# A change to a kernel

A Trainium2 kernel in raw Bass. Each change is traced through the code before it is run; then its result is given, and at the end why.

## The inputs

From the reference program:

~~~python
D_MODEL = 1024
BATCH = 1
SEQ = 512
DEPTH = 1
MEM_LEN = 256
ATT_W = D_MODEL // 2
ATT_HD = 64
ATT_HEADS = ATT_W // ATT_HD
DILATED = ((128, 1), (512, 4), (2048, 16))
BLK = 128
ML_W = D_MODEL // 2
ML_HEADS = 4
ML_HD = ML_W // ML_HEADS
CHUNK = 128
CONV_K = 4
MIX_W = ATT_W + ML_W
SPLITS = [ATT_W, 2 * ATT_W, 3 * ATT_W, 3 * ATT_W + 2 * ML_W, 3 * ATT_W + 3 * ML_W, 3 * ATT_W + 4 * ML_W]
W_IN = 3 * ATT_W + 4 * ML_W + 2 * ML_HEADS
XA_HEADS = 4
XA_HD = D_MODEL // XA_HEADS
D_FF = ((8 * D_MODEL // 3 + 255) // 256) * 256
REL_BUCKETS = 32
REL_MAX_DIST = 2048
ALPHA = (2 * DEPTH) ** 0.25
BETA = (8 * DEPTH) ** -0.25
LN_EPS = 1e-5
NEG = -1e30
kernel_name = 'hymba_dilated_mlstm_macaron_deepnorm'
_drawn_inputs = setup_inputs
def setup_inputs(seed: int = 0) -> dict:
    key = jax.random.key(seed)
    ks = jax.random.split(key, 20)
    f32 = jnp.float32
    nrm = lambda k, shape, scale: jax.random.normal(k, shape, f32) * scale
    return {
        'x': nrm(ks[0], (BATCH, SEQ, D_MODEL), 1.0),
        'mem': nrm(ks[1], (BATCH, MEM_LEN, D_MODEL), 1.0),
        'rel_bias': nrm(ks[2], (REL_BUCKETS, ATT_HEADS), 0.1),
        'ln_g': 1.0 + nrm(ks[3], (DEPTH, 4, D_MODEL), 0.02),
        'ln_b': nrm(ks[4], (DEPTH, 4, D_MODEL), 0.02),
        'ffn_w_gate': nrm(ks[5], (DEPTH, 2, D_MODEL, D_FF), D_MODEL ** -0.5),
        'ffn_w_up': nrm(ks[6], (DEPTH, 2, D_MODEL, D_FF), D_MODEL ** -0.5),
        'ffn_w_down': nrm(ks[7], (DEPTH, 2, D_FF, D_MODEL), BETA * D_FF ** -0.5),
        'w_in': nrm(ks[8], (DEPTH, D_MODEL, W_IN), D_MODEL ** -0.5),
        'conv_w': nrm(ks[9], (DEPTH, CONV_K, 2 * ML_W), CONV_K ** -0.5),
        'conv_b': nrm(ks[10], (DEPTH, 2 * ML_W), 0.02),
        'ig_bias': nrm(ks[11], (DEPTH, ML_HEADS), 0.1),
        'fg_bias': jnp.linspace(3.0, 6.0, ML_HEADS, dtype=f32)[None] + nrm(ks[12], (DEPTH, ML_HEADS), 0.1),
        'ml_norm_g': 1.0 + nrm(ks[13], (DEPTH, ML_W), 0.02),
        'w_out': nrm(ks[14], (DEPTH, MIX_W, D_MODEL), BETA * MIX_W ** -0.5),
        'xq_w': nrm(ks[15], (DEPTH, D_MODEL, D_MODEL), D_MODEL ** -0.5),
        'xkv_w': nrm(ks[16], (DEPTH, D_MODEL, 2 * D_MODEL), D_MODEL ** -0.5),
        'xo_w': nrm(ks[17], (DEPTH, D_MODEL, D_MODEL), BETA * D_MODEL ** -0.5),
    }
def setup_inputs(seed=0):
    import zlib
    import numpy as np
    out = dict(_drawn_inputs(seed))
    spreads = {}
    factors = {'rel_bias': 8.0, 'conv_b': 8.0, 'ig_bias': 8.0, 'ml_norm_g': 8.0}
    for name, (base, spread) in spreads.items():
        noise = np.random.default_rng([zlib.crc32(name.encode()), seed]).standard_normal(out[name].shape)
        drawn = base * np.exp(spread * noise) if base else spread * noise
        out[name] = __import__('jax').numpy.asarray(drawn.astype(out[name].dtype))
    for name, factor in factors.items():
        out[name] = (out[name] * factor).astype(out[name].dtype)
    return out
~~~

## The kernel

This version passes the check below. Parts that the changes do not touch are left out, as marked.

~~~python
import math
from contextlib import ExitStack
import concourse.bass as bass
from concourse import mybir
F32 = mybir.dt.float32
F32R = mybir.dt.float32r
ALU = mybir.AluOpType
ACT = mybir.ActivationFunctionType
AXX = mybir.AxisListType.X
P = 128
LN_EPS = 1e-5
ALPHA = 2 ** 0.25
RAW = 3
SPL = 6
# ... lines 15 to 23 left out
        self.eng, self.sem, self.base, self.k = eng, sem, 0, 0
# ... lines 25 to 36 left out
def macaron_layer(nc, x, mem_cols, ln_g, ln_b, units, gate_cols, ig_bias, fg_bias, ml_g,
                  bias_by_key, lnm, conv_cols, g_rows, out):
    S, D = x.shape[1], x.shape[2]
    KT = D // P
# ... lines 41 to 43 left out
    AH = bias_by_key.shape[0]
    AW = D // 2
    HD = AW // AH
    PAIRS = AH // 2
    MH = ig_bias.shape[1]
    MW = D // 2
    XH = 4
    XSCALE = (D // XH) ** -0.5
    CK = conv_cols.shape[1] // KT - 1
    GW = 32 + MH
    NA = AH * NB
    NX = XH * NB
    assert (S, D, MB, MW // MH, KT, HD, CK) == (512, 1024, 2, P, 8, 64, 4)
    assert FT % 3 == 1 and (FT - TAIL) % SPL == 0 and SPL == 2 * RAW
    U_F1 = KT - 4
    U_VA = U_F1 + 3 * FT
    U_QK = U_VA + 4
    U_C0 = U_QK + 2 * PAIRS
    U_VM = U_C0 + 2
    U_C1 = U_VM + 4
    U_OM = U_C1 + 2
    U_C2 = U_OM + 4
    U_XK = U_C2 + 4
    U_WO = U_XK + KT
    U_XV = U_WO + KT
    U_XQ = U_XV + KT
    U_XO = U_XQ + KT
    U_F2 = U_XO + KT
    U_END = U_F2 + 3 * FT
# ... lines 73 to 78 stand in the diff
    G_C0 = G_QK + 2 * PAIRS
    G_VM = G_C0 + 2
    G_C1 = G_VM + NB
    G_OM = G_C1 + 2
    G_C2 = G_OM + NB
    G_CONV = [G_C0, G_C0 + 1, G_C1, G_C1 + 1, G_C2, G_C2 + 1, G_C2 + 2, G_C2 + 3]
    def evacuated(g):
        return g + 1 if g < G_QK else g + 1 - 2 * PAIRS
    ctx = ExitStack()
    with ctx:
        KB = 1024
        start = -(-nc.sbuf_base // 64) * 64
        size = (nc.sbuf_usable_end - start) // 64 * 64 - 64
        ctx.enter_context(nc.sbuf_tensor("slab", [P, (size + start - nc.sbuf_base) // 4], F32))
        cursor = [start]
        def at(name, shape, offset, dt=F32):
            return nc.alloc_sbuf_tensor_at(name, shape, dt, offset=offset)
        def sb(name, shape, dt=F32):
            n = 4
            for s in shape[1:]:
                n *= s
            t = at(name, shape, cursor[0], dt)
            cursor[0] += -(-n // 32) * 32
            assert cursor[0] <= start + size, "SBUF is full"
            return t
        xn = sb("xn", [P, NB, D])
        whi = [sb(f"whi{s}", [P, D], F32R) for s in range(SPL)]
        wlo = [sb(f"wlo{s}", [P, D], F32R) for s in range(SPL)]
        raw = [sb(f"raw{s}", [P, D]) for s in range(RAW)]
# ... lines 108 to 112 left out
        nmax = sb("nmax", [P, NA])
        rsum = sb("rsum", [P, NA])
        rinv = sb("rinv", [P, NA])
# ... lines 116 to 145 left out
        xth = [at("xth0", [P, KT, S], ar, F32R), at("xth1", [P, KT, S], ar + 32 * KB, F32R),
               at("xth2", [P, KT, S], ar, F32R), at("xth3", [P, KT, S], XTF[1], F32R)]
        xtl = [at("xtl0", [P, KT, S], ar + 16 * KB, F32R), at("xtl1", [P, KT, S], ar + 48 * KB, F32R),
# ... lines 149 to 179 left out
        ps = [ctx.enter_context(nc.psum_tensor(f"ps{b}", [P, 512], F32)) for b in range(8)]
        def sem(name):
            return ctx.enter_context(nc.semaphore(name))
        x_in = [sem(f"x_in{b}") for b in range(NB)]
        raw_in = [sem(f"raw_in{s}") for s in range(RAW)]
        wb_in = [sem(f"wb_in{s}") for s in range(2)]
        small_in = sem("small_in")
        mem_in = sem("mem_in")
        gb_in = sem("gb_in")
        wb_ready = sem("wb_ready")
        row_out = sem("row_out")
        pool_ok = sem("pool_ok")
        pool_step = sem("pool_step")
        hi_done = sem("hi_done")
        lo_done = sem("lo_done")
        unit_used = sem("unit_used")
        hhi_done = sem("hhi_done")
        hlo_done = sem("hlo_done")
        wg_hi_done = sem("wg_hi_done")
        wg_done = sem("wg_done")
        eg_ready = sem("eg_ready")
        h_done = sem("h_done")
        grp_done = sem("grp_done")
        acc_done = sem("acc_done")
        mean_done = sem("mean_done")
        rstd_done = sem("rstd_done")
        ln_done = sem("ln_done")
        out_ready = sem("out_ready")
# ... lines 208 to 213 stand in the diff
        kl_zeroed = sem("kl_zeroed")
        grow_ready = sem("grow_ready")
        f_ready = sem("f_ready")
        ig_done = sem("ig_done")
        fabs_done = sem("fabs_done")
        flog_done = sem("flog_done")
        rows_done = sem("rows_done")
        g_out = sem("g_out")
        gsp_in = sem("gsp_in")
        gcol_ready = sem("gcol_ready")
        acol_done = sem("acol_done")
        emin_done = sem("emin_done")
        lg_ready = sem("lg_ready")
        lg_done = sem("lg_done")
        nmax_done = sem("nmax_done")
        p_done = sem("p_done")
        tr_done = sem("tr_done")
        pt_done = sem("pt_done")
        pv_done = sem("pv_done")
        o_done = sem("o_done")
        ot_done = sem("ot_done")
        mt_ev = sem("mt_ev")
        conv_y = sem("conv_y")
        conv_tanh_done = sem("conv_tanh_done")
        conv_out = sem("conv_out")
        om_done = sem("om_done")
        gdiag_done = sem("gdiag_done")
        e_done = sem("e_done")
# ... lines 242 to 264 left out
        def _(sp):
            def load(c, i=None):
                if i is not None or c >= RAW:
                    sp.wait_ge(lo_done, lin(c - RAW + 1, SPL, i))
                src = units[c] if i is None else units[bass.ds(c + i * SPL, 1)].rearrange("a p c -> (a p) c")
                sp.dma_start(raw[c % RAW][:, :], src).then_inc(raw_in[c % RAW], 16)
# ... lines 271 to 275 left out
            for b in range(NB):
                for h in range(2):
                    c = slice(h * 512, h * 512 + 512)
# ... lines 279 to 282 left out
        def _(pool):
# ... lines 284 to 302 left out
            pool.wait_ge(unit_used, U_VA)
            pool.wait_ge(pool_ok, 2)
            for s in range(2):
                for e in range(2):
                    other = slice(HD - e * HD, P - e * HD)
# ... lines 308 to 326 left out
            pool.wait_ge(lg_done, NA)
            pool.dma_start(gsp[:, :, :], g_rows.partition_broadcast(P)).then_inc(gsp_in, 16)
            pool.wait_ge(gsp_in, 16)
            pool.wait_ge(tr_done, NA)
# ... lines 331 to 333 left out
            pool.wait_ge(pv_done, NA)
# ... lines 335 to 341 left out
        def _(pe):
            mm = nc.tensor.matmul
            def need(u, i=None):
                pe.wait_ge(lo_done, lin(u + 1, SPL, i))
            def three(dst, lh, ll, rh, rl, start, stop):
                mm(dst, lh, rh, start=start, stop=False)
                mm(dst, lh, rl, start=False, stop=False)
                return mm(dst, ll, rh, start=False, stop=stop)
            def cols_part(u, dst, xh, xl, k0, k1, rows=slice(None), used=True):
                s = u % SPL
                for k in range(k0, k1):
                    last = three(dst, whi[s][:, k * P:(k + 1) * P], wlo[s][:, k * P:(k + 1) * P],
                                 xh[:, k, rows], xl[:, k, rows], k == 0, k == KT - 1)
                if k1 == KT and used:
                    last.then_inc(unit_used, 1)
            def transpose_rows(n, b):
                pe.wait_ge(ln_done, NB * (n - 1) + b + 1)
                for k in range(KT):
                    last = nc.tensor.transpose(ps[2 * b + k // 4][:, (k % 4) * P:(k % 4 + 1) * P],
                                               xn[:, b, k * P:(k + 1) * P], ident[:, :])
                last.then_inc(xtr_done, 1)
            def ffn_up(n):
                u0, xh, xl = U_FFN[n], xth[3 * n], xtl[3 * n]
                def tile(f, i=None):
                    bank = 2 * (f % 3)
                    if i is not None or n or f >= 3:
                        pe.wait_ge(h_done, lin(FT * n + f - 2, 3, i))
                    need(u0 + 2 * f, i)
                    cols_part(u0 + 2 * f, ps[bank][:, :], xh, xl, 0, KT)
# ... lines 371 to 382 stand in the diff
                        pe.wait_ge(xlo_done, NB * 2 + 2 * half + 2)
                        rows = slice(half * 256, half * 256 + 256)
                        for u in range(4):
                            if half == 0:
                                need(u0 + u)
                            cols_part(u0 + u, ps[u][:, rows], xh, xl, 0, KT, rows, half == 1)
                            if half == 0 and u in (1, 2):
                                transpose_rows(3 * n, u + 1)
                tile(2)
                with pe.Fori(1, FT // 3) as i:
                    for f in range(3):
                        tile(f, i)
                tile(FT - 1)
            def product(n, k, b, start, stop, halves=(0, 1)):
                u0, nk, h0 = DOWN[n]
                u, s = u0 + k, (h0 + k) % SPL
                for half in halves:
                    c = slice(half * 512, half * 512 + 512)
                    last = three(ps[2 * b + half][:, :], hhi[s][:, b * P:(b + 1) * P],
                                 hlo[s][:, b * P:(b + 1) * P], whi[u % SPL][:, c], wlo[u % SPL][:, c],
                                 start, stop)
                return last
            def need_both(n, k, i=None):
                need(DOWN[n][0] + k, i)
                pe.wait_ge(hlo_done, lin(DOWN[n][2] + k + 1, SPL, i))
            def open_block(n, b, k0=0, k1=TAIL, used=False):
                for k in range(k0, k1):
                    if b == 3:
                        need_both(n, k)
                    last = product(n, k, b, k == 0, False)
                    if used:
                        last.then_inc(unit_used, 1)
            def down(n, order, first):
                nk = DOWN[n][1]
                def k_tile(k, i=None):
# ... lines 418 to 423 left out
                    last.then_inc(unit_used, 1)
# ... lines 425 to 434 left out
                for b in range(NB):
                    for half in range(2):
                        end = b == NB - 1 and half == 1
                        for k in range(nk - TAIL, nk):
                            if b == 0 and half == 0:
                                need_both(n, k)
                            last = product(n, k, b, False, k == nk - 1, (half,))
                            if end:
                                last.then_inc(unit_used, 1)
                        if not end:
                            last.then_inc(acc_done, 1)
                    if n < 3 and b in (1, 2):
                        transpose_rows(n + 1, b - 1)
            def rows_block(u0, b, dst, xh, xl):
                for t in range(4):
                    if b == 0:
                        need(u0 + t)
                    s = (u0 + t) % SPL
                    for kk in range(2):
                        k = 2 * t + kk
                        last = three(dst, xh[:, k, b * P:(b + 1) * P], xl[:, k, b * P:(b + 1) * P],
                                     whi[s][:, kk * 512:(kk + 1) * 512], wlo[s][:, kk * 512:(kk + 1) * 512],
                                     k == 0, k == KT - 1)
                    if b == NB - 1:
                        last.then_inc(unit_used, 1)
                if b < NB - 1:
                    last.then_inc(grp_done, 1)
            def warm(count):
# ... lines 463 to 469 stand in the diff
            for b in range(NB):
                if b in (1, 2):
                    transpose_rows(1, b + 1)
                pe.wait_ge(xlo_done, b + 1)
                rows_block(U_VA, b, ps[2 * b][:, :], xh, xl)
            pe.wait_ge(wg_done, 1)
            for k in range(KT):
                last = three(ps[1][0:GW, :], wg_hi[:, k, :], wg_lo[:, k, :], xh[:, k, :], xl[:, k, :], k == 0, k == KT - 1)
            last.then_inc(grow_ready, 1)
            def bank_free(g):
                p, t = divmod(g - 2 - G_QK, 2)
                if g < G_QK + 2:
                    pe.wait_ge(pj_ev, NB)
                elif p < PAIRS:
                    pe.wait_ge(head_hi_done, 6 * p + (2, 6)[t])
                    pe.wait_ge(head_lo_done, 4 * p + (2, 4)[t])
                else:
                    pe.wait_ge(pj_ev, evacuated(g - 2))
            def project(u, g, k0=0, k1=KT):
                if k0 == 0:
                    need(u)
                    bank_free(g)
                cols_part(u, ps[6 + g % 2][:, :], xh, xl, k0, k1)
            project(U_QK, G_QK)
            project(U_QK + 1, G_QK + 1)
            def gate_columns():
                pe.wait_ge(rows_done, 1)
# ... lines 497 to 501 left out
            def logits(n):
                h, i = divmod(n, NB)
                p, e = divmod(h, 2)
                if i == 0:
                    pe.wait_ge(head_hi_done, 6 * p + 4 + 2 * e)
                    pe.wait_ge(head_lo_done, 4 * p + 3 + e)
                if n == 0:
                    pe.wait_ge(kl_zeroed, 4)
                if n == 1:
                    pe.wait_ge(ig_done, 1)
                if n >= 2:
                    pe.wait_ge(lg_done, n - 1)
                w = (i + 1) * P
                q = qs[p % 2][e][:, i * P:w]
                mm(ps[n % 2][:, 0:w], q, kh[p % 2][e][:, 0:w], start=True, stop=False)
                mm(ps[n % 2][:, 0:w], q, kl[p % 2][e][:, 0:w], start=False, stop=True).then_inc(lg_ready, 1)
# ... lines 518 to 523 left out
                for j in range(n % NB + 1):
                    last = nc.tensor.transpose(ps[2 + n % 2][:, j * P:(j + 1) * P],
                                               lg[n % 3][:, j * P:(j + 1) * P], ident[:, :])
                last.then_inc(tr_done, 1)
            def values(n):
                h, i = divmod(n, NB)
                pe.wait_ge(pt_done, n + 1)
                if n == 1:
                    pe.wait_ge(acol_done, 1)
                    pe.wait_ge(emin_done, 1)
                if n >= 2:
                    pe.wait_ge(o_done, n - 1)
                for j in range(i + 1):
                    last = mm(ps[4 + n % 2][:, 0:HD], pt[n % PTS][:, j * P:(j + 1) * P],
                              va[:, j, h * HD:(h + 1) * HD], start=j == 0, stop=j == i)
                last.then_inc(pv_done, 1)
            def transpose_o(t):
                if t < PAIRS:
                    pe.wait_ge(o_done, 2 * NB * (t + 1))
                    pe.wait_ge(pt_done, min(8 * t + 10, NA))
                else:
                    pe.wait_ge(hn_done, t - PAIRS + 1)
                if t:
                    pe.wait_ge(mt_ev, t)
                o = ob[t % 2 if t < PAIRS else t - PAIRS]
                for i in range(NB):
                    last = nc.tensor.transpose(ps[3][:, i * P:(i + 1) * P], o[:, i, :], ident[:, :])
                last.then_inc(ot_done, 1)
# ... lines 552 to 575 stand in the diff
            for b in range(3):
                attention(NA + b)
                rows_group(U_VM, G_VM, b)
            transpose_o(PAIRS - 1)
            rows_group(U_VM, G_VM, 3)
            def kq(h, j):
                s = NB * h + j
                if j == 0:
                    pe.wait_ge(conv_out, 2 * h + 2)
                if s < 2:
                    pe.wait_ge(lg_done, NA)
                else:
                    pe.wait_ge(st_done, s - 1)
                mm(ps[j % 2][:, 0:S - j * P], qk[(2 * h + 1) % 4][:, j * P:(j + 1) * P],
                   qk[(2 * h) % 4][:, j * P:S], start=True, stop=True).then_inc(kq_done, 1)
            def numerators(h):
                pe.wait_ge(st_done, NB * (h + 1))
                if h == 0:
                    pe.wait_ge(pj_ev, evacuated(G_VM + NB - 1))
                    pe.wait_ge(pool_ok, 2)
                    pe.wait_ge(o_done, NA)
                else:
                    pe.wait_ge(fin1_done, h)
                for i in range(NB):
                    c = 256 * (i % 2)
                    for j in range(i + 1):
                        slot = (NA + NB * h + j) % PTS
                        last = mm(ps[4 + i // 2][:, c:c + P + 1], pt[slot][:, (i - j) * P:(i - j + 1) * P],
                                  vx[:, j, h, :], start=j == 0, stop=j == i)
                last.then_inc(mpv_done, 1)
            def mem_key(t):
# ... lines 607 to 609 left out
                elif t >= 2:
                    pe.wait_ge(xk_ev, t - 1)
                need(U_XK + t)
                cols_part(U_XK + t, ps[6 + t % 2][:, 0:MB * P], mth, mtl, 0, KT)
            for h in range(MH):
                kq(h, 0)
                kq(h, 1)
                if h == 0:
                    project(U_C1, G_C1)
                elif h == 1:
                    project(U_C2, G_C2)
                elif h == 3:
# ... lines 622 to 624 left out
                if h == 0:
                    project(U_C1 + 1, G_C1 + 1)
                    rows_group(U_OM, G_OM, 0)
                elif h == 1:
                    project(U_C2 + 1, G_C2 + 1)
                elif h == 3:
# ... lines 631 to 635 left out
                elif h == 1:
                    project(U_C2 + 2, G_C2 + 2)
                    project(U_C2 + 3, G_C2 + 3)
                elif h == 2:
# ... lines 640 to 642 left out
            for h in range(MH - 1):
                mem_key(5 + h)
                transpose_o(PAIRS + h)
            def first(b):
                if b == 3:
                    pe.wait_ge(xk_ev, KT)
                elif b == 0:
                    pe.wait_ge(st_done, NB * MH)
                elif b == 2:
# ... lines 652 to 657 left out
            for k in range(KT):
# ... lines 659 to 661 left out
                need(u)
                for b in range(MB):
                    for half in range(2):
                        c = slice(half * 512, half * 512 + 512)
                        last = three(ps[2 * b + half][:, :], mth[:, k, b * P:(b + 1) * P],
                                     mtl[:, k, b * P:(b + 1) * P], whi[u % SPL][:, c], wlo[u % SPL][:, c],
                                     k == 0, k == KT - 1)
                last.then_inc(unit_used, 1)
            def query(t, k0=0, k1=KT):
                if k0 == 0:
                    if t >= 2:
                        pe.wait_ge(xq_ev, t - 1)
                    need(U_XQ + t)
                cols_part(U_XQ + t, ps[6 + t % 2][:, :], xth[2], xtl[2], k0, k1)
# ... lines 676 to 678 left out
            for n in range(NX + 4):
# ... lines 680 to 690 left out
                elif n == NX - NB:
# ... lines 692 to 694 left out
                if n < NX:
                    h, i = divmod(n, NB)
# ... lines 697 to 702 left out
                    for c in range(2):
                        last = mm(ps[n % 2][:, 0:MB * P], qx[(2 * h + c) % 4][:, i * P:(i + 1) * P],
                                  km[:, 2 * h + c, :], start=c == 0, stop=c == 1)
                    last.then_inc(xl_ready, 1)
                if n >= 6 and (n - 6) % NB < 2:
                    h, c = divmod(n - 6, NB)
# ... lines 709 to 712 left out
                    for b in range(MB):
                        last = mm(ps[4 + c][:, :], vmem[:, b, (2 * h + c) * P:(2 * h + c + 1) * P],
# ... lines 715 to 719 left out
                elif n < NX:
# ... lines 721 to 724 left out
                elif n == NX:
                    pe.wait_ge(xe_done, NX)
                    open_block(2, 0, 0, 2)
                elif n == NX + 1:
# ... lines 729 to 733 left out
        def _(act):
# ... lines 735 to 737 left out
            def split(c, i=None):
                if c >= U_END:
                    return
                act.wait_ge(raw_in[c % RAW], lin(16 * (c // RAW + 1), 16 * SPL // RAW, i))
                if i is not None or c >= SPL:
                    act.wait_ge(unit_used, lin(c - SPL + 1, SPL, i))
                fn(whi[c % SPL][:, :], raw[c % RAW][:, :], ACT.Copy).then_inc(hi_done, 1)
            def split_act(n, k, src, i=None):
                u0, nk, h0 = DOWN[n]
                if i is not None or k >= SPL:
                    act.wait_ge(unit_used, lin(u0 + k - SPL + 1, SPL, i))
                fn(hhi[(h0 + k) % SPL][:, :], src, ACT.Copy).then_inc(hhi_done, 1)
            def x_hi(n, b):
                act.wait_ge(xtr_done, NB * (n - 1) + b + 1)
                for h in range(2):
                    fn(xth[n][:, 4 * h:4 * h + 4, b * P:(b + 1) * P],
# ... lines 754 to 770 left out
            def ffn_up(n):
                u0 = U_FFN[n]
                act.preload_act_table_set("exp_and_others")
                def tile(f, i=None):
                    split(u0 + 2 * f + AHEAD, i)
                    act.wait_ge(unit_used, lin(u0 + 2 * f + 1, SPL, i) if n or f >= 2 or i is not None else KT)
# ... lines 777 to 824 left out
            def split_opening(k):
                act.wait_ge(raw_in[k % RAW], 16 * (k // RAW + 1))
                fn(xth[0][:, k, :], raw[k % RAW][:, 0:S], ACT.Copy).then_inc(xhi_done, 1)
                if k >= SPL:
                    act.wait_ge(unit_used, k - SPL + 1)
                fn(whi[k % SPL][:, 0:512], raw[k % RAW][:, S:], ACT.Copy).then_inc(hi_done, 1)
# ... lines 831 to 840 left out
            def va_block(b):
                ready = (grp_done, b + 1) if b < 3 else (unit_used, U_VA + 4)
# ... lines 843 to 854 left out
            def half(e):
                return slice(e * HD, e * HD + HD)
            def q_hi(p):
                act.wait_ge(unit_used, U_QK + 2 * p + 1)
                for e in range(2):
                    fn(qs[p % 2][e][half(e), :], ps[6 + G_QK % 2][half(e), :], ACT.Copy).then_inc(head_hi_done, 1)
            def k_hi(p, e):
                act.wait_ge(unit_used, U_QK + 2 * p + 2)
                for d in (e, 1 - e):
                    fn(kh[p % 2][e][half(d), :], ps[7 - G_QK % 2][half(e), :], ACT.Copy).then_inc(head_hi_done, 1)
            def conv_tile(t):
                if t >= 2:
                    act.wait_ge(conv_out, t - 1)
                evacuate(G_CONV[t], craw[t % 2][:, CK - 1:], unit_used, U_CONV[t] + 1)
            def conv_tanh(t):
                act.wait_ge(conv_y, t + 1)
                fn(craw[t % 2][:, CK - 1:], cy[t % 2][:, :], ACT.Tanh, scale=0.5).then_inc(conv_tanh_done, 1)
            split(U_QK + 4)
            q_hi(0)
            act.wait_ge(fabs_done, 1)
            step.link(fn(r_e[:, :], r_e[:, :], ACT.Exp, scale=-1.0))
            fn(r_e[:, :], r_e[:, :], ACT.Ln, bias=1.0).then_inc(flog_done, 1)
            split(U_QK + 5)
            k_hi(0, 0)
            k_hi(0, 1)
            act.preload_act_table_set("exp_and_others")
            def exp_min():
                act.wait_ge(gcol_ready, 1)
                act.wait_ge(acol_done, 1)
                fn(emin[:, :, :], ps[5][:, 16:32].rearrange("p (b c) -> p b c", b=NB), ACT.Exp)\
                    .then_inc(emin_done, 1)
            def probs(n):
                w = (n % NB + 1) * P
                act.wait_ge(nmax_done, n + 1)
                fn(lg[n % 3][:, 0:w], lg[n % 3][:, 0:w], ACT.Exp, bias=nmax[:, n:n + 1],
                   accum_out=rsum[:, n:n + 1]).then_inc(p_done, 1)
            def p_copy(n):
                w = (n % NB + 1) * P
                act.wait_ge(tr_done, n + 1)
                if n >= PTS:
                    act.wait_ge(pv_done, n - PTS + 1)
                fn(pt[n % PTS][:, 0:w], ps[2 + n % 2][:, 0:w], ACT.Copy).then_inc(pt_done, 1)
            def mt_copy(t):
# ... lines 898 to 918 stand in the diff
            conv_tile(1)
            p_copy(NA - 2)
            split(U_VM + 4)
            def vm_block(b):
                ready = (grp_done, 3 + b + 1) if b < 3 else (unit_used, U_VM + 4)
                evacuate(G_VM + b, vx[:, b, :, 0:P], *ready)
            def om_block(b):
                ready = (grp_done, 6 + b + 1) if b < 3 else (unit_used, U_OM + 4)
                evacuate(G_OM + b, om[:, b, :], *ready, func=ACT.Tanh, scale=0.5)
            act.wait_ge(pool_ok, 2)
            vm_block(0)
            p_copy(NA - 1)
            split(U_VM + 5)
            vm_block(1)
            conv_tanh(1)
            vm_block(2)
            mt_copy(PAIRS - 1)
            split(U_VM + 6)
            split(U_VM + 7)
            vm_block(3)
            def weights(h, j):
                s = NB * h + j
                if s == 0:
                    act.wait_ge(gsp_in, 16)
                    act.wait_ge(gdiag_done, 1)
                    act.wait_ge(acol_done, 1)
                if s >= 2:
                    act.wait_ge(st_done, s - 1)
# ... lines 947 to 958 left out
            def key_tile(t):
                act.wait_ge(unit_used, U_XK + t + 1)
# ... lines 961 to 964 left out
            conv_tile(2)
# ... lines 966 to 968 left out
            conv_tile(3)
# ... lines 970 to 982 left out
            conv_tile(4)
# ... lines 984 to 987 left out
            conv_tile(5)
            conv_tanh(5)
            split(U_C2 + 2 + AHEAD)
            conv_tile(6)
            split(U_C2 + 3 + AHEAD)
            conv_tile(7)
# ... lines 994 to 1017 left out
            for h in range(MH - 1):
                split(U_XK + 5 + h + AHEAD)
                key_tile(5 + h)
                mt_copy(PAIRS + h)
# ... lines 1022 to 1030 left out
            act.wait_ge(unit_used, U_XV + KT)
# ... lines 1032 to 1034 left out
            def query(t):
                act.wait_ge(unit_used, U_XQ + t + 1)
# ... lines 1037 to 1041 left out
            for n in range(NX + 5):
                if n % 2 == 0 and 2 <= n <= 12:
                    query(1 + n // 2)
                if 2 <= n < NX + 2:
                    h, i = divmod(n - 2, NB)
# ... lines 1047 to 1059 left out
                if n >= 7 and (n - 7) % NB < 2:
                    h, c = divmod(n - 7, NB)
# ... lines 1062 to 1071 left out
        def _(dve):
            v = nc.vector
            step = Steps(dve, v_step)
            def split(c, i=None):
                if c >= U_END:
                    return
                dve.wait_ge(hi_done, lin(c + 1, SPL, i))
                v.tensor_tensor(wlo[c % SPL][:, :], raw[c % RAW][:, :], whi[c % SPL][:, :].bitcast(F32),
                                ALU.subtract).then_inc(lo_done, 1)
            def split_act(n, k, src, i=None):
# ... lines 1082 to 1084 left out
                v.tensor_tensor(hlo[s][:, :], src, hhi[s][:, :].bitcast(F32), ALU.subtract).then_inc(hlo_done, 1)
            def x_lo(n, b):
                for h in range(2):
                    dve.wait_ge(xhi_done, KT + 2 * (NB * (n - 1) + b) + h + 1)
                    blk = (slice(None), slice(4 * h, 4 * h + 4), slice(b * P, (b + 1) * P))
                    last = v.tensor_tensor(xtl[n][blk], ps[2 * b + h][:, :].rearrange("p (k c) -> p k c", k=4),
                                           xth[n][blk].bitcast(F32), ALU.subtract)
                last.then_inc(xlo_done, 1)
            def norm(n, b):
                for h in range(2):
                    if b < NB - 1 or h == 0:
                        dve.wait_ge(acc_done, (2 * NB - 1) * n + 2 * b + h + 1)
                    else:
                        dve.wait_ge(unit_used, DOWN[n][0] + DOWN[n][1])
# ... lines 1099 to 1114 left out
                else:
                    for h in range(2):
                        c = slice(h * 512, h * 512 + 512)
# ... lines 1118 to 1124 left out
            def ffn_up(n):
                u0 = U_FFN[n]
                def tile(f, i=None):
# ... lines 1128 to 1133 left out
                    dve.wait_ge(unit_used, lin(u0 + 2 * f + 2, SPL, i) if n or f or i is not None else KT)
# ... lines 1135 to 1139 left out
                if n == 0:
                    dve.wait_ge(wg_hi_done, 1)
                    v.tensor_tensor(wg_lo[:, :, :], wg_raw[:, :, :], wg_hi[:, :, :].bitcast(F32), ALU.subtract)\
# ... lines 1143 to 1155 left out
                        split(u0 + k + AHEAD, i)
                        split_h(n, k + 3, i)
                split_h(n, FT - 1)
                tail(3 * n)
            def mt_down(n):
                split(DOWN[n][0] + AHEAD)
                split(DOWN[n][0] + 1 + AHEAD)
                for k in range(4, KT):
                    split_mt(n, k)
                    if k < 6:
                        split(DOWN[n][0] + k - 2 + AHEAD)
                tail(n)
            def tail(n):
                ut = DOWN[n][0] + DOWN[n][1] - TAIL
                split(ut + AHEAD)
                norm(n, 0)
                split(ut + AHEAD + 1)
                norm(n, 1)
                if n < 3:
                    x_lo(n + 1, 0)
                norm(n, 2)
                if n < 3:
                    x_lo(n + 1, 1)
                split(ut + AHEAD + 2)
                split(ut + AHEAD + 3)
                norm(n, 3)
                if n < 3:
                    x_lo(n + 1, 2)
# ... lines 1184 to 1190 stand in the diff
            ffn_up(0)
            ffn_down(0)
            split(U_VA + 4)
            split(U_VA + 5)
            x_lo(1, 3)
            split(U_VA + 6)
            split(U_VA + 7)
            def half(e):
                return slice(e * HD, e * HD + HD)
            def q_lo(p):
                for e in range(2):
                    dve.wait_ge(head_hi_done, 6 * p + 1 + e)
                    v.tensor_tensor(qs[p % 2][e][half(1 - e), :], ps[6 + G_QK % 2][half(e), :],
                                    qs[p % 2][e][half(e), :].bitcast(F32), ALU.subtract).then_inc(head_lo_done, 1)
            def k_lo(p, e):
                dve.wait_ge(head_hi_done, 6 * p + 4 + 2 * e)
                v.tensor_tensor(kl[p % 2][e][half(e), :], ps[7 - G_QK % 2][half(e), :],
                                kh[p % 2][e][half(e), :].bitcast(F32), ALU.subtract).then_inc(head_lo_done, 1)
            for s in range(2):
                step.link(v.memset(craw[s][:, 0:CK - 1], 0.0))
            step.link(v.memset(r_one[:, :], 1.0))
            split(U_QK + 4)
            dve.wait_ge(f_ready, 1)
            step.link(v.tensor_scalar(r_f[:, :], r_f[:, :], gbias[:, 1:2], None, ALU.add))
            v.scalar_tensor_tensor(out=r_e[:, :], in0=r_f[:, :], scalar=-1.0, in1=r_f[:, :],
                                   op0=ALU.mult, op1=ALU.max).then_inc(fabs_done, 1)
            v.tensor_scalar(r_ig[:, :], ps[1][0:MH, :], gbias[:, 0:1], None, ALU.add).then_inc(ig_done, 1)
            q_lo(0)
            dve.wait_ge(flog_done, 1)
            step.link(v.scalar_tensor_tensor(out=r_f[:, :], in0=r_f[:, :], scalar=0.0, in1=r_e[:, :],
                                             op0=ALU.min, op1=ALU.subtract))
            step.link(v.tensor_tensor_scan(r_sum[:, :], r_one[:, :], r_f[:, :], 0.0, ALU.mult, ALU.add))
            dve.wait_ge(ig_done, 1)
            step.link(v.tensor_tensor(r_a[:, :], r_ig[:, :], r_sum[:, :], ALU.subtract))
            step.link(v.tensor_tensor_scan(grow[:, :], r_a[:, :], r_a[:, :], 0.0, ALU.max, ALU.max))
            v.scalar_tensor_tensor(out=r_f[:, :], in0=r_sum[:, :], scalar=-1.0, in1=grow[:, :],
                                   op0=ALU.mult, op1=ALU.subtract).then_inc(rows_done, 1)
            split(U_QK + 5)
            k_lo(0, 0)
            k_lo(0, 1)
            def logits(n):
                h, i = divmod(n, NB)
                w = (i + 1) * P
                dve.wait_ge(lg_ready, n + 1)
                if i == 0:
                    dve.wait_ge(wb_ready, h + 1)
                if n >= 3:
                    dve.wait_ge(tr_done, n - 2)
                v.scalar_tensor_tensor(out=lg[n % 3][:, 0:w], in0=ps[n % 2][:, 0:w], scalar=HD ** -0.5,
                                       in1=wb[h % 2][:, S - w:S], op0=ALU.mult, op1=ALU.add).then_inc(lg_done, 1)
                dve.wait_ge(lg_done, n + 1)
                v.tensor_reduce(nmax[:, n:n + 1], lg[n % 3][:, 0:w], AXX, ALU.max, negate=True).then_inc(nmax_done, 1)
            def divide(n):
                h, i = divmod(n, NB)
                p = h // 2
                dve.wait_ge(pv_done, n + 1)
                if n % 8 == 0 and p >= 2:
                    dve.wait_ge(ot_done, p - 1)
                step.link(v.reciprocal(rinv[:, n:n + 1], rsum[:, n:n + 1]))
                v.tensor_scalar(ob[p % 2][:, i, (h % 2) * HD:(h % 2 + 1) * HD], ps[4 + n % 2][:, 0:HD],
                                rinv[:, n:n + 1], None, ALU.mult).then_inc(o_done, 1)
            def conv(t):
                c = t // 2 + MH * (t % 2)
                y, r = cy[t % 2], craw[t % 2]
                dve.wait_ge(pj_ev, evacuated(G_CONV[t]))
                step.link(v.tensor_scalar(y[:, :], r[:, 0:S], ccol[:, c:c + 1],
                                          ccol[:, CK * KT + c:CK * KT + c + 1], ALU.mult, ALU.add))
                for j in range(1, CK):
                    last = v.scalar_tensor_tensor(out=y[:, :], in0=r[:, j:j + S], scalar=ccol[:, KT * j + c:KT * j + c + 1],
                                                  in1=y[:, :], op0=ALU.mult, op1=ALU.add)
                    if j < CK - 1:
                        step.link(last)
                last.then_inc(conv_y, 1)
            def silu(t):
                y, e = cy[t % 2], craw[t % 2][:, CK - 1:]
                dve.wait_ge(conv_tanh_done, t + 1)
                if t >= 4:
                    dve.wait_ge(kq_done, NB * (t // 2 - 1))
# ... lines 1269 to 1283 stand in the diff
                        .then_inc(acol_done, 1)
                if n % 4 == 2:
                    split(U_QK + 2 + n // 4 + AHEAD)
                if n == 29:
                    conv(0)
            divide(NA - 3)
            silu(0)
            conv(1)
            split(U_VM + 4)
            divide(NA - 2)
            split(U_VM + 5)
            divide(NA - 1)
            silu(1)
            split(U_VM + 6)
            split(U_VM + 7)
            def sigmoid_om(b):
                dve.wait_ge(pj_ev, evacuated(G_OM + b))
                v.tensor_scalar(om[:, b, :], om[:, b, :], 1.0, 0.5, ALU.add, ALU.mult).then_inc(om_done, 1)
            def weigh(h, j):
                s = NB * h + j
                w = S - j * P
                dve.wait_ge(kq_done, s + 1)
                dve.wait_ge(e_done, s + 1)
                if s < PTS:
                    dve.wait_ge(pv_done, NA + s - PTS + 1)
                else:
                    dve.wait_ge(mpv_done, (s - PTS) // NB + 1)
                v.scalar_tensor_tensor(out=pt[(NA + s) % PTS][:, 0:w], in0=ps[j % 2][:, 0:w], scalar=float(P) ** -0.5 / 4,
                                       in1=ew[j % 2][:, 0:w], op0=ALU.mult, op1=ALU.mult).then_inc(st_done, 1)
            def gated(h):
                dve.wait_ge(mpv_done, h + 1)
                if h == 0:
                    dve.wait_ge(emin_done, 1)
                    dve.wait_ge(om_done, NB)
                if h >= 2:
                    dve.wait_ge(unit_used, U_XK)
# ... lines 1320 to 1348 left out
            def head_norm(h):
# ... lines 1350 to 1352 left out
                for i in range(NB):
                    step.inc(v.tensor_scalar(o[:, i, :], o[:, i, :], hmv[:, h, i, 0:1], hrs[:, h, i:i + 1],
                                             ALU.subtract, ALU.mult))
# ... lines 1356 to 1358 left out
            def mem_lo(b):
                dve.wait_ge(mhi_done, b + 1)
                rows = slice(4 * b, 4 * b + 4)
                v.tensor_tensor(mtl[:, rows, :], memn[:, rows, :], mth[:, rows, :].bitcast(F32), ALU.subtract)\
# ... lines 1363 to 1468 left out
def kernel(**inputs):
# ... lines 1470 to 1480 left out
    def cols(m, t):
# ... lines 1482 to 1487 left out
    def ffn(n, first):
        g, u, d = a['ffn_w_gate'][0, n], a['ffn_w_up'][0, n], a['ffn_w_down'][0, n]
        return [cols(m, f) for f in range(first, g.shape[1] // P) for m in (g, u)] + rows(d)
# ... lines 1491 to 1495 left out
    for t in range(att // P):
        units += [cols(w_in, t), cols(w_in, att // P + t)]
    def conv_pair(h):
        return [cols(w_in, 3 * att // P + h), cols(w_in, 4 * att // P + h)]
    units += conv_pair(0) + rows4(5 * att) + conv_pair(1) + rows4(6 * att) + conv_pair(2) + conv_pair(3)
    units += [cols(xkv, t) for t in range(dim // P)] + rows(a['w_out'][0]) + rows(xkv[:, dim:])
    units += [cols(a['xq_w'][0], t) for t in range(dim // P)] + rows(a['xo_w'][0]) + ffn(1, 0)
# ... lines 1503 to 1522 left out
~~~

## The check

Each version is built for the chip and then run in the instruction-level simulator with its race detector on. The run must end, and the outputs must be finite and agree with the reference within bounds. A version can fail by a data race, a semaphore race, a deadlock, NaN or inf, wrong values, a read of memory that it has not written, or a refusal by the build. The simulator fills memory that was never written with NaN and refuses most reads of bytes that still belong to an earlier tile.

## Change 1, to the kernel above

~~~diff
--- before.py
+++ after.py
@@ -73,6 +73,7 @@
     U_FFN = [U_F1, U_F2]
     assert units.shape[0] == U_END and U_END % SPL == 0
     SPLIT_STEPS = [9, 10, 12, 13]
+    LEAD = 2
     DOWN = [(U_F1 + 2 * FT, FT, 0), (U_WO, KT, FT), (U_XO, KT, FT + KT), (U_F2 + 2 * FT, FT, FT + 2 * KT)]
     U_CONV = [U_C0, U_C0 + 1, U_C1, U_C1 + 1, U_C2, U_C2 + 1, U_C2 + 2, U_C2 + 3]
     G_QK = NB
@@ -208,6 +209,7 @@
         xtr_done = sem("xtr_done")
         xhi_done = sem("xhi_done")
         xlo_done = sem("xlo_done")
+        first_lo_done = sem("first_lo_done")
         pj_ev = sem("pj_ev")
         head_hi_done = sem("head_hi_done")
         head_lo_done = sem("head_lo_done")
@@ -371,12 +373,23 @@
                     need(u0 + 2 * f + 1, i)
                     cols_part(u0 + 2 * f + 1, ps[bank + 1][:, :], xh, xl, 0, KT)
                 if n == 0:
-                    for k in range(KT):
+                    cols = [slice(u * P, (u + 1) * P) for u in range(4)]
+                    pe.wait_ge(hi_done, 1)
+                    for u in range(4):
+                        mm(ps[u][:, :], whi[0][:, cols[u]], xh[:, 0, :], start=True, stop=False)
+                    pe.wait_ge(first_lo_done, 1)
+                    for u in range(4):
+                        mm(ps[u][:, :], whi[0][:, cols[u]], xl[:, 0, :], start=False, stop=False)
+                    need(0)
+                    for u in range(4):
+                        last = mm(ps[u][:, :], wlo[0][:, cols[u]], xh[:, 0, :], start=False, stop=False)
+                    last.then_inc(unit_used, 1)
+                    for k in range(1, KT):
                         need(k)
                         for u in range(4):
                             cols = slice(u * P, (u + 1) * P)
                             last = three(ps[u][:, :], whi[k % SPL][:, cols], wlo[k % SPL][:, cols],
-                                         xh[:, k, :], xl[:, k, :], k == 0, k == KT - 1)
+                                         xh[:, k, :], xl[:, k, :], False, k == KT - 1)
                         last.then_inc(unit_used, 1)
                 else:
                     for half in range(2):
@@ -463,7 +476,7 @@
                 for _ in range(count):
                     mm(ps[7][:, 0:P], ident[:, :], ident[:, :], start=True, stop=True)
             pe.wait_ge(pool_ok, 1)
-            warm(14)
+            warm(9)
             ffn_up(0)
             down(0, (3, 1, 2, 0), lambda b: pe.wait_ge(h_done, {3: 1, 1: FT - 2, 2: FT - 1, 0: FT}[b]))
             xh, xl = xth[1], xtl[1]
@@ -552,24 +565,20 @@
             def attention(n):
                 if 2 <= n < NA + 2:
                     transpose_p(n - 2)
-                if n < NA and n % 8:
+                if n < NA:
                     logits(n)
                 if 3 <= n < NA + 3:
                     values(n - 3)
-                if n < NA and n % 8 == 0:
-                    logits(n)
+            project(U_QK + 2, G_QK + 2, 0, 2 * LEAD)
             for n in range(NA):
-                q = 2 + n // 4
-                quarter = (U_QK + q, G_QK + q, 2 * (n % 4), 2 * (n % 4) + 2)
-                if n % 8 == 0:
-                    project(*quarter)
+                t, k = divmod(n + LEAD, 4)
                 attention(n)
                 if n % 8 == 4 and n >= 12:
                     transpose_o((n - 12) // 8)
                 if n == 2:
                     gate_columns()
-                if n % 8:
-                    project(*quarter)
+                if n + LEAD < NA:
+                    project(U_QK + 2 + t, G_QK + 2 + t, 2 * k, 2 * k + 2)
             def rows_group(u0, g, b):
                 bank_free(g + b)
                 rows_block(u0, b, ps[6 + (g + b) % 2][:, :], xh, xl)
@@ -898,21 +907,20 @@
                 act.wait_ge(ot_done, t + 1)
                 fn(mt[1][:, t * S:(t + 1) * S], ps[3][:, :], ACT.Copy).then_inc(mt_ev, 1)
             for n in range(NA):
-                if n % 8 == 4 and n < NA - 4:
-                    q_hi(n // 8 + 1)
-                elif n % 8 == 0 and n:
-                    k_hi(n // 8, 0)
-                elif n == NA - 4:
-                    conv_tile(0)
                 if n >= 2:
                     p_copy(n - 2)
-                if n % 8 == 1 and n > 1:
-                    k_hi(n // 8, 1)
                 if n % 8 == 4 and n >= 12:
                     mt_copy((n - 12) // 8)
                 probs(n)
                 if n == 2:
                     exp_min()
+                p, m = divmod(n + LEAD, 8)
+                if m == 4 and p < PAIRS - 1:
+                    q_hi(p + 1)
+                elif m < 2 and 0 < p < PAIRS:
+                    k_hi(p, m)
+                elif n == NA - 4 - LEAD:
+                    conv_tile(0)
                 if n % 4 == 2:
                     split(U_QK + 2 + n // 4 + AHEAD)
             conv_tanh(0)
@@ -1184,7 +1192,9 @@
             step.link(v.memset(eps_col[:, :], LN_EPS))
             for k in range(KT):
                 dve.wait_ge(xhi_done, k + 1)
-                v.tensor_tensor(xtl[0][:, k, :], raw[k % RAW][:, 0:S], xth[0][:, k, :].bitcast(F32), ALU.subtract)
+                last = v.tensor_tensor(xtl[0][:, k, :], raw[k % RAW][:, 0:S], xth[0][:, k, :].bitcast(F32), ALU.subtract)
+                if k == 0:
+                    last.then_inc(first_lo_done, 1)
                 dve.wait_ge(hi_done, k + 1)
                 v.tensor_tensor(wlo[k % SPL][:, 0:512], raw[k % RAW][:, S:], whi[k % SPL][:, 0:512].bitcast(F32),
                                 ALU.subtract).then_inc(lo_done, 1)
@@ -1269,15 +1279,14 @@
                 v.scalar_tensor_tensor(out=qk[t % 4][:, :], in0=e, scalar=1.0, in1=y[:, :],
                                        op0=ALU.add, op1=ALU.mult).then_inc(conv_out, 1)
             for n in range(NA):
-                if n % 8 == 0 and n:
-                    k_lo(n // 8, 0)
                 logits(n)
-                if n % 8 == 1 and n > 1:
-                    k_lo(n // 8, 1)
-                elif n % 8 == 4 and n < NA - 4:
-                    q_lo(n // 8 + 1)
                 if n >= 3:
                     divide(n - 3)
+                p, m = divmod(n + LEAD, 8)
+                if m == 4 and p < PAIRS - 1:
+                    q_lo(p + 1)
+                elif m < 2 and 0 < p < PAIRS:
+                    k_lo(p, m)
                 if n == 2:
                     dve.wait_ge(gcol_ready, 1)
                     v.tensor_copy(acol[:, :, :], ps[5][:, 0:16].rearrange("p (b c) -> p b c", b=NB))\
~~~

### Trace

**Step 1. The hunks in order.**
- `LEAD = 2`: a constant for the PE, ACT and DVE attention loops.
- `first_lo_done`: one new semaphore.
- PE `ffn_up(0)`: k = 0 is split into hi*hi, hi*lo and lo*hi passes over ps[0..3]. It waits on `hi_done`, `first_lo_done` and `need(0)`. Later k pass start=False.
- `warm(14)` becomes `warm(9)` on ps[7].
- PE attention loop: projection into ps[6]/ps[7] runs two quarters ahead, and `logits(n)` always precedes `values`.
- ACT loop: `q_hi`, `k_hi` and `conv_tile(0)` move by LEAD and go after `probs` and `exp_min`.
- DVE opening: the xtl write for k = 0 increments `first_lo_done`.
- DVE loop: `q_lo` and `k_lo` move by LEAD, after `divide` and before the `acol` copy.

**Step 2. Opening matmuls: are all operands written before each pass?**
ACT `split_opening(0)` writes `xth[0][:, 0, :]`, then `whi[0][:, 0:512]` with `hi_done`. PE waits `hi_done` 1, so the whi read is covered directly. The xth write precedes it on ACT, which the Trainium skill, on TensorE's queue depths, describes as strict FIFO. That gives queue order; the later `need(0)` follows DVE's own `xhi_done` wait, but the first pass runs before it. The xth read therefore leans on in-order completion within ACT. The unchanged code leans on the same kind of order for `xtl[0]`: its write carried no increment, and PE read it after the following DVE write's `lo_done`. The lean is a small residual doubt. The xl pass has `first_lo_done` 1, and the wlo pass has `need(0)`.

**Step 3. Opening flags and counts.**
Banks 0..3 each receive start=True once, on a full 128 x 512 output, then accumulate twice at k = 0 and three times for each k = 1..7. `three(..., False, k == KT - 1)` stops at k = 7. `unit_used` rises once at k = 0 and once for each of the other seven, eight in all, as before. The list `cols` is consumed before the loop rebinds it to a slice, and `tile` does not read it. The warm matmuls touch only ps[7] and are only fewer.

**Step 4. PE projection coverage.**
With PAIRS = 4 and NA = 32, the pre-loop call does unit U_QK+2, k 0..4. At n = 0, `divmod(2, 4)` = (0, 2) gives k 4..6. At n = 1 comes 6..8, which raises `unit_used` to U_QK+3. At n = 2 comes (1, 0), unit U_QK+3, k 0..2. Midway, n = 14 gives (4, 0), unit U_QK+6. The last is n = 29: (7, 3), unit U_QK+9 = U_C0+1, k 6..8. Every quarter runs once.

**Step 5. Are the banks free?**
The pre-loop project calls `bank_free(G_QK+2)`: hi 2 and lo 2, met by `q_hi(0)` and `q_lo(0)`. At n = 2, `bank_free(G_QK+3)` asks for hi 6 and lo 4, met by the pair 0 k copies before the ACT and DVE loops. At n = 26, G_QK+9 asks for hi 24 and lo 16, whose producers stand at n = 23. Those counts cover complete reads of ps[6] or ps[7].

**Step 6. Double buffers.**
`q_hi(p+1)` writes `qs[(p+1) % 2]`, last read by logits of pair p-1, ending at n = 8p-1. It waits on the q unit, whose last matmul is issued at n = 8p+1. TensorE matmuls complete in program order per the Trainium skill's tensor engine page, so that wait covers the old reads. The k unit is later still. `conv_tile(0)` at n = 26 waits on U_C0+1, finished at PE n = 25; its `elif` is reached because m = 4 and p = 3 fails `p < PAIRS - 1`.

**Step 7. Does moving `logits` ahead of `values` at n % 8 == 0 close a cycle?**
At n = 8 it waits hi 10 and lo 7, produced by ACT and DVE at n = 6. It also waits `lg_done` 7. Neither needs `values(5)` at PE n = 8, because `divide(5)` falls at DVE n = 8, after DVE's own logits(8). No cycle arises from this move.

**Step 8. Do ACT and DVE agree on the order of their work at n = 2?**
n = 2 gives `divmod(4, 8)` = (0, 4), so pair 1's q copies fall in the same trip as the gate columns.
DVE at n = 2 runs `logits(2)`, skips `divide`, then runs `q_lo(1)`. Its first wait is `head_hi_done` at `6 * p + 1 + e` = 7. Only after it comes `dve.wait_ge(gcol_ready, 1)` and the `acol` copy with `.then_inc(acol_done, 1)`.
ACT at n = 2 runs `p_copy(0)`, `probs(2)`, then `exp_min()`, and only then `q_hi(1)`. `exp_min` has `act.wait_ge(acol_done, 1)`.

**Step 9. Can either wait be met otherwise?**
`head_hi_done` stands at 6 after `q_hi(0)`, `k_hi(0, 0)` and `k_hi(0, 1)`. The seventh increment is in `q_hi(1)`, behind `exp_min` on ACT. The printed increment of `acol_done` is the DVE copy behind `q_lo(1)`; the name `acol` is DVE's to write. So ACT waits for DVE's copy while DVE waits for ACT's q copy. PE cannot help: `gate_columns` at n = 2 can supply `gcol_ready`, but it increments neither of the two.

**Step 10. Was this cycle absent before?**
The removed ACT line ran `q_hi(n // 8 + 1)` first at n = 4, and DVE's `q_lo(1)` was at n = 4 too, both after the n = 2 exchange. With LEAD = 2 the two meet in one trip, and the engines take them in opposite orders. PE continues until `values(1)`, which waits `emin_done` 1, and stops as well.

**Step 11. Other trips.**
At n = 6, 7, 10 and later, ACT's copies follow only `probs(n)`, which needs DVE's `logits(n)`, itself ahead of the DVE copy. `divide(n-3)` needs PE `values(n-3)`, fed by an earlier ACT trip. Those trips would run.

**Step 12. Weighing.**
The n = 2 cycle depends on no timing: each engine's wait stands ahead of the increment that the other needs. The opening's xth read is at most a slight race risk and follows an order the kernel already uses. The forecast is a hang in the attention loop at its third trip, with ACT on `acol_done` and DVE on `head_hi_done` 7.

Verdict before the run: it deadlocks (chance of passing: 2 in 100).

### Result

The version deadlocked.

~~~text
DeadlockException: Deadlock detected!
simulate(): machine quiescent with 12 timeline(s) still parked — deadlock:
  Core 0: DVE waits for ACT, ACT waits for DVE.
  The program has branches, so an instruction said to be still to come may never run.
  Core 0: DVE is stuck at I-6385 (TensorTensor, kernel.py:1213): head_hi_done (Sem136) is 6 and must be >= 7. ACT I-5002 (Activation, kernel.py:746) would add 1, but comes 1 instruction after I-5000, where ACT is stuck; 17 more instructions would add to it.
  Core 0: ACT is stuck at I-5000 (Activation, kernel.py:746): acol_done (Sem148) is 0 and must be >= 1. DVE I-6389 (TensorCopy, kernel.py:1292) would add 1, but comes 2 instructions after I-6385, where DVE is stuck.
  Core 0: SP is stuck at I-7667 (FusedRegOps, just before kernel.py:272): lo_done (Sem117) is 80 and must be >= 81. DVE I-6391 (TensorTensor, kern
~~~

## Trying a fix

Step 9 found this. DVE's `head_hi_done` at 6 instead of 7 is its `q_lo(1)`, ACT's `acol_done` at 0 its `exp_min`; SP's cut-off line, `lo_done` 80 of 81, likely follows. DVE must copy `acol` first, as before the change.

~~~diff
--- before.py
+++ after.py
@@ -1283,4 +1283,8 @@
                 if n >= 3:
                     divide(n - 3)
+                if n == 2:
+                    dve.wait_ge(gcol_ready, 1)
+                    v.tensor_copy(acol[:, :, :], ps[5][:, 0:16].rearrange("p (b c) -> p b c", b=NB))\
+                        .then_inc(acol_done, 1)
                 p, m = divmod(n + LEAD, 8)
                 if m == 4 and p < PAIRS - 1:
@@ -1288,8 +1292,4 @@
                 elif m < 2 and 0 < p < PAIRS:
                     k_lo(p, m)
-                if n == 2:
-                    dve.wait_ge(gcol_ready, 1)
-                    v.tensor_copy(acol[:, :, :], ps[5][:, 0:16].rearrange("p (b c) -> p b c", b=NB))\
-                        .then_inc(acol_done, 1)
                 if n % 4 == 2:
                     split(U_QK + 2 + n // 4 + AHEAD)
~~~

DVE's `acol` copy now waits only for `gcol_ready`, which PE supplies at n = 2 before any need of pair 1's copies. `exp_min` can then finish, and `q_hi(1)` releases `q_lo(1)`. Every count stays the same. At n = 6 PE needs hi 8 and lo 6, which the trip at n = 2 supplies. The remaining risk is a later fault in the shifted projections that the hang hid, or a left-out wait. Chance of passing: 90 in 100.

The patched version passed the check.

The run bears out the order exchange at trip 2, and the later shifted trips ran to the end; the patched version was not run on a chip. It cures the fault and keeps `LEAD`, and `q_lo(1)` stays in trip 2, now behind the `acol` copy. "DVE must copy `acol` first" is too strong: ACT running `q_hi(1)` before `exp_min()` would also break the cycle. That PE supplies `gcol_ready` at n = 2 guessed at left-out lines.

## Why change 1 failed

Two in-order streams deadlock when each has its wait ahead of the increment that the other needs. The rule comes from the code's order alone. Before the change, the gate-column exchange stood two trips ahead of pair 1's q copies on both engines. A chip would hang too; the Trainium skill's page on debugging hangs lists unsatisfiable semaphore waits among the causes.

The trace in hindsight. Steps 8 and 9 decided it and hold. Step 10 has one false point: "PE continues until `values(1)`, which waits `emin_done` 1, and stops as well". `values(1)` first waits `pt_done` 2, and `p_copy(1)` belongs to ACT trip 3, never reached in the failing run, so PE would park there at the latest; the printed message does not show PE's place. Step 9's remark that `gate_columns` can supply `gcol_ready` rested on left-out lines; the passing run bears out that the wait is met. Step 11's "follow only `probs(n)`" leaves out `p_copy(n - 2)`, which stands ahead of the copies too; those trips did run. Step 2's doubt concerns `xth[0]`, whose write raises `xhi_done` although PE's first pass does not wait for it. That is in the patched version too: the check accepts it, which settles nothing for a chip.

To carry over. When a change moves waits or increments between engines, within a trip or across trips, compare on every engine involved their order against each other exchange that they pass or come to stand beside, and look for a cycle in which each wait stands ahead of the increment that another engine in the cycle needs.
